# A change to a kernel

A Trainium2 kernel in Tile. Each change is traced through the code before it is run; then its result is given, and at the end why.

## The inputs

From the reference program:

~~~python
D_MODEL = 2048
BATCH = 1
SEQ = 512
DEPTH = 2
N_MIXERS = 4
HEAD_DIM = 128
N_HEADS = D_MODEL // HEAD_DIM
N_KV_HEADS = 4
GROUP = N_HEADS // N_KV_HEADS
INNER = N_HEADS * HEAD_DIM
KV_WIDTH = N_KV_HEADS * HEAD_DIM
IDX_HEADS = 16
IDX_DIM = 64
DSA_TOPK = 256
MOBA_BLOCK = 256
MOBA_TOPK = 3
RET_HEADS = 8
RET_QK_DIM = D_MODEL // RET_HEADS
RET_V_DIM = 2 * RET_QK_DIM
RET_INNER = RET_HEADS * RET_V_DIM
RET_CHUNK = 128
Q_BLOCK = 128
ROPE_THETA = 10000.0
EPS = 1e-6
NEG = -1e30
A_WIDTHS = (INNER, KV_WIDTH, KV_WIDTH, INNER, IDX_HEADS * IDX_DIM, IDX_DIM, IDX_HEADS)
B_WIDTHS = (INNER, KV_WIDTH, KV_WIDTH, INNER)
C_WIDTHS = (RET_HEADS * RET_QK_DIM, RET_HEADS * RET_QK_DIM, RET_INNER, RET_INNER)
D_WIDTHS = (INNER, INNER, INNER, INNER, N_HEADS)
kernel_name = "hybrid_dsa_moba_retnet_fox_trunk"
_drawn_inputs = setup_inputs
def setup_inputs(seed: int = 0) -> dict:
    key = jax.random.key(seed)
    ks = jax.random.split(key, 21)
    nA, nB, nC, nD = (n_layers_of(m) for m in range(N_MIXERS))
    def dense(k, shape, fan_in):
        return jax.random.normal(k, shape, jnp.float32) * fan_in ** -0.5
    def gain(k, shape):
        return 1.0 + 0.02 * jax.random.normal(k, shape, jnp.float32)
    return {
        'x': jax.random.normal(ks[0], (BATCH, SEQ, D_MODEL), jnp.float32),
        'a_norm': gain(ks[1], (nA, D_MODEL)),
        'a_w_in': dense(ks[2], (nA, D_MODEL, sum(A_WIDTHS)), D_MODEL),
        'a_q_norm': gain(ks[3], (nA, HEAD_DIM)),
        'a_k_norm': gain(ks[4], (nA, HEAD_DIM)),
        'a_w_out': dense(ks[5], (nA, INNER, D_MODEL), INNER),
        'b_norm': gain(ks[6], (nB, D_MODEL)),
        'b_w_in': dense(ks[7], (nB, D_MODEL, sum(B_WIDTHS)), D_MODEL),
        'b_q_norm': gain(ks[8], (nB, HEAD_DIM)),
        'b_k_norm': gain(ks[9], (nB, HEAD_DIM)),
        'b_w_out': dense(ks[10], (nB, INNER, D_MODEL), INNER),
        'c_norm': gain(ks[11], (nC, D_MODEL)),
        'c_w_in': dense(ks[12], (nC, D_MODEL, sum(C_WIDTHS)), D_MODEL),
        'c_gn': gain(ks[13], (nC, RET_INNER)),
        'c_w_out': dense(ks[14], (nC, RET_INNER, D_MODEL), RET_INNER),
        'd_norm': gain(ks[15], (nD, D_MODEL)),
        'd_w_in': dense(ks[16], (nD, D_MODEL, sum(D_WIDTHS)), D_MODEL),
        'd_f_bias': jax.random.uniform(ks[17], (nD, N_HEADS), jnp.float32, minval=1.0, maxval=4.0),
        'd_q_norm': gain(ks[18], (nD, HEAD_DIM)),
        'd_k_norm': gain(ks[19], (nD, HEAD_DIM)),
        'd_w_out': dense(ks[20], (nD, INNER, D_MODEL), INNER),
    }
def setup_inputs(seed=0):
    import zlib
    import numpy as np
    out = dict(_drawn_inputs(seed))
    spreads = {}
    factors = {'a_norm': 4.894,
     'a_q_norm': 8.0,
     'a_k_norm': 8.0,
     'b_norm': 8.0,
     'b_q_norm': 8.0,
     'b_k_norm': 8.0}
    for name, (base, spread) in spreads.items():
        noise = np.random.default_rng([zlib.crc32(name.encode()), seed]).standard_normal(out[name].shape)
        drawn = base * np.exp(spread * noise) if base else spread * noise
        out[name] = __import__('jax').numpy.asarray(drawn.astype(out[name].dtype))
    for name, factor in factors.items():
        out[name] = (out[name] * factor).astype(out[name].dtype)
    return out
~~~

## The kernel

This version passes the check below.

~~~python
from contextlib import ExitStack
import numpy as np
import concourse.bass as bass
import concourse.tile as tile
from concourse import mybir
from concourse.masks import make_identity
F32 = mybir.dt.float32
F32R = mybir.dt.float32r
BF = mybir.dt.bfloat16
AF = mybir.ActivationFunctionType
OP = mybir.AluOpType
PSUM = bass.MemoryType.PSUM
DRAM = bass.MemoryType.DRAM
P = 128
T = 512
D = 2048
KT = D // P
NQ = T // P
HEADS = 16
GROUP = 4
IDXH = 16
KEEP = 128
EPS = 1e-6
NEG = -1e30
GONE = -3e38
QOFF = {3: 0, 2: 512, 0: 896, 1: 1024}
KOFF = {0: 0, 1: 512, 3: 896, 2: 1024}
class Tile:
    def __init__(self, name, src, X, done, cols=P, t0=0, single=False):
        self.name, self.src, self.X, self.done, self.cols, self.t0 = name, src, X, done, cols, t0
        self.single = single
        self.raw = [None] * 4
        self.cut = [None] * 4
        self.z = None
class Paced:
    def __init__(self, engine, per_column):
        self.engine, self.per_column, self.until = engine, per_column, 0.0
    def __getattr__(self, name):
        f = getattr(self.engine, name)
        def issue(out, *args, **kw):
            n = int(np.prod(out.shape[1:])) if name != "max" else int(np.prod(args[0].shape[1:]))
            self.until += 0.07 + self.per_column * n
            return f(out, *args, **kw)
        return issue
    def slot(self, t):
        self.until = max(self.until, t)
class Layer:
    def __init__(self, L, w, wo, X, qg, kg):
        self.L, self.w, self.wo, self.X, self.qg, self.kg = L, w, wo, X, qg, kg
        self.q, self.sc, self.g, self.B, self.V, self.K = {}, {}, {}, {}, {}, {}
        self.qslot = {}
        self.head = 0
        self.slot = -10
        self.open = True
def build(tc, a):
    nc = tc.nc
    ctx = ExitStack()
    pool = lambda name, bufs=1, **k: ctx.enter_context(tc.tile_pool(name=name, bufs=bufs, **k))
    cp = pool("const")
    ap = pool("acts")
    bp = pool("branch")
    wp = pool("weights")
    kp = pool("work")
    dp = pool("dram", space=DRAM)
    pp = pool("psum", space=PSUM)
    ctx.enter_context(tc.manual_schedule())
    def t512(tag, name, dt=F32, bufs=None, p=None, cols=T):
        return (p or kp).tile([P, cols], dt, tag=tag, name=name, **({"bufs": bufs} if bufs else {}))
    def tmp(name):
        return t512("t", name, bufs=5)
    def small(tag, name, bufs=2):
        return kp.tile([P, NQ], F32, tag=tag, name=name, bufs=bufs)
    def ps(tag, name, bufs):
        return pp.tile([P, T], F32, tag=tag, name=name, bufs=bufs)
    pss = lambda name: ps("s", name, 3)
    psm = lambda name: ps("sm", name, 1)
    units = []
    hooks = {}
    fill = []
    now = [0]
    SPLIT = 2
    def later(k, f):
        hooks.setdefault(now[0] + k, []).append(f)
    def at(slot, f):
        hooks.setdefault(slot, []).append(f)
    SLOT, SPARE = 2.6, 0.5
    dve, gps = Paced(nc.vector, 1.05e-3), Paced(nc.gpsimd, 2.1e-3)
    loads = []
    def plan_loads():
        seen = {}
        for i, (t, q) in enumerate(units):
            key = (t.name, q if t.single else q // 2)
            if key not in seen:
                seen[key] = len(loads)
                loads.append([t, q, 1 if t.single else 2, i])
            loads[seen[key]][3] = i
    RAW = 3
    issued = [0]
    def load(upto, most=99):
        while most and issued[0] < len(loads) and (issued[0] < RAW or loads[issued[0] - RAW][3] <= upto):
            t, q, m, _ = loads[issued[0]]
            raw = wp.tile([P, 4 * m, t.cols], F32, tag="raw", name=f"raw_{t.name}_{q}", bufs=RAW)
            src = t.src.rearrange("p (k n) -> p k n", n=t.cols)
            nc.sync.dma_start(raw, src[:, 4 * q:4 * (q + m)])
            for k in range(m):
                t.raw[q + k] = raw[:, 4 * k:4 * k + 4]
            issued[0] += 1
            most -= 1
    def split(i):
        if i >= len(units):
            return
        t, q = units[i]
        hi = wp.tile([P, 4, t.cols], F32R, tag="whi", name=f"whi_{t.name}_{q}", bufs=3)
        lo = wp.tile([P, 4, t.cols], F32R, tag="wlo", name=f"wlo_{t.name}_{q}", bufs=3)
        r = t.raw[q]
        nc.scalar.copy(hi, r)
        eng = gps if fill else dve
        eng.tensor_tensor(lo, r, hi.bitcast(F32), op=OP.subtract)
        t.cut[q] = (hi, lo)
    def products(i):
        t, q = units[i]
        if q == 0:
            t.z = ps("pj", f"z_{t.name}", 3)
        hi, lo = t.cut[q]
        o = t.z[:t.cols, :T - t.t0]
        for k in range(4):
            kt = 4 * q + k
            xh, xl = (x[:, t.t0:] for x in t.X[kt])
            nc.tensor.matmul(o, lhsT=hi[:, k], rhs=xh, start=kt == 0, stop=False)
            nc.tensor.matmul(o, lhsT=hi[:, k], rhs=xl, start=False, stop=False)
            nc.tensor.matmul(o, lhsT=lo[:, k], rhs=xh, start=False, stop=kt == KT - 1)
        if q == 3:
            t.done(t.z)
    def add(t, quarters=range(4)):
        units.extend((t, q) for q in quarters)
    gains = cp.tile([P, 2 * KT + 4], F32, name="gains")
    ident = cp.tile([P, P], F32, name="ident")
    make_identity(nc, ident)
    ones = cp.tile([P, 1], F32, name="ones")
    dve.memset(ones, 1.0)
    ones_bf = cp.tile([P, 1], BF, name="ones_bf")
    dve.memset(ones_bf, 1.0)
    mhalf = cp.tile([P, NQ], F32, name="mhalf")
    dve.memset(mhalf, -0.5)
    cos = cp.tile([P, T], F32, name="cos")
    sin = cp.tile([P, T], F32, name="sin")
    mask = cp.tile([P, 1280], BF, name="mask")
    def colsum(sq, name):
        t = psm(name)
        for j in range(NQ):
            nc.tensor.matmul(t[:, j:j + 1], lhsT=sq[:, j * P:(j + 1) * P], rhs=ones, start=True, stop=True)
        return t[:, :NQ]
    def bcast(col, name):
        t = psm(name)
        for j in range(NQ):
            nc.tensor.transpose(t[:, j * P:(j + 1) * P], col[:, j:j + 1].to_broadcast([P, P]), ident)
        return t
    def cut_hi(hi, src):
        nc.scalar.copy(hi, src)
    def cut_lo(lo, src, hi):
        dve.tensor_tensor(lo, src, hi.bitcast(F32), op=OP.subtract)
    def layer_stats(Y, ssum):
        L = Y.L
        s = colsum(ssum, f"ss{L}")
        def columns():
            ms = small("ms", f"ms{L}", 1)
            dve.tensor_scalar(ms, s, 1.0 / D, EPS, op0=OP.mult, op1=OP.add)
            Y.rc = small("rc", f"rc{L}", 1)
            gps.tensor_tensor(Y.rc, ms, mhalf, op=OP.pow)
            Y.ce = small("ce", f"ce{L}", 1)
            dve.tensor_scalar(Y.ce, ms, EPS, None, op0=OP.mult)
            Y.cq = small("cq", f"cq{L}", 1)
            dve.tensor_scalar(Y.cq, ms, EPS * P, None, op0=OP.mult)
        def rows():
            b = bcast(Y.rc, f"rb{L}")
            def keep():
                Y.rstd = cp.tile([P, T], F32, tag="rstd", name=f"rstd{L}")
                nc.scalar.copy(Y.rstd, b)
            later(1, keep)
        later(1, columns)
        later(2, rows)
    def rope(z, g, name):
        t1 = tmp(f"t1_{name}")
        t2 = tmp(f"t2_{name}")
        dve.scalar_tensor_tensor(t1, z, g, cos, op0=OP.mult, op1=OP.mult)
        for o, i in ((0, 64), (64, 0)):
            dve.scalar_tensor_tensor(t2[o:o + 64], z[i:i + 64], g[i:i + 64], sin[i:i + 64],
                                           op0=OP.mult, op1=OP.mult)
        (dve if fill else gps).tensor_tensor(t1, t1, t2, op=OP.add)
        return t1
    def square(z, name):
        sq = t512("sq", f"sq_{name}", bufs=1)
        nc.scalar.activation(sq, z, AF.Square)
        return sq
    class Norm:
        def __init__(self, z, name):
            self.name = name
            self.sq = square(z, name)
            self.b = [t512(f"b{i}", f"b{i}_{name}", BF, bufs=1) for i in range(3)]
            nc.scalar.copy(self.b[0], self.sq)
        def middle(self):
            eng = dve if fill else gps
            eng.tensor_tensor(self.sq, self.sq, self.b[0], op=OP.subtract)
            nc.scalar.copy(self.b[1], self.sq)
            eng.tensor_tensor(self.b[2], self.sq, self.b[1], op=OP.subtract)
        def sums(self):
            t = psm(f"cs_{self.name}")
            for j in range(NQ):
                for i in range(3):
                    nc.tensor.matmul(t[:, j:j + 1], lhsT=self.b[i][:, j * P:(j + 1) * P], rhs=ones_bf,
                                     start=i == 0, stop=i == 2)
            return t[:, :NQ]
    def k_tile(Y, g):
        n = f"k{Y.L}_{g}"
        early = Y.L == 0 and g == 1
        v = Layer.__new__(Layer)
        def s1():
            v.n = Norm(v.z, n)
            v.r = rope(v.z, Y.kg, n)
        def s2():
            v.n.middle()
        def s2b():
            v.s = v.n.sums()
        def s3():
            u = small("u", f"u_{n}")
            dve.scalar_tensor_tensor(u, v.s, 1.0 / P, Y.ce, op0=OP.mult, op1=OP.add)
            v.rk = small("rk", f"rk_{n}", 1)
            gps.tensor_tensor(v.rk, u, mhalf, op=OP.pow)
        def s4():
            v.b = bcast(v.rk, f"b_{n}")
        def s5():
            dve.tensor_tensor(v.r, v.r, v.b, op=OP.mult)
            p, th, tl = (bp, "bh15", "bl15") if early else (kp, "kh", "kl")
            kh = t512(th, f"kh_{n}", F32R, p=p)
            kl = t512(tl, f"kl_{n}", F32R, p=p)
            cut_hi(kh, v.r)
            Y.K[g] = (kh, kl)
        def s6():
            cut_lo(Y.K[g][1], v.r, Y.K[g][0])
        def done(z):
            v.z = z
            for k, f in ((1, s1), (2, s2), (3, s2b), (4, s3), (5, s4), (6, s5), (7, s6)):
                later(k, f)
        add(Tile(n, Y.w[16 + g], Y.X, done))
    def v_tile(Y, g):
        n = f"v{Y.L}_{g}"
        early = Y.L == 0 and g == 1
        v = Layer.__new__(Layer)
        def s1():
            v.t = tmp(f"vt_{n}")
            dve.tensor_tensor(v.t, v.z, Y.rstd, op=OP.mult)
        def s2():
            v.p = psm(f"tv_{n}")
            for j in range(NQ):
                nc.tensor.transpose(v.p[:, j * P:(j + 1) * P], v.t[:, j * P:(j + 1) * P], ident)
        def s3():
            p, th, tl = (bp, "bh14", "bl14") if early else (kp, "vh", "vl")
            vh = t512(th, f"vh_{n}", F32R, p=p)
            vl = t512(tl, f"vl_{n}", F32R, p=p)
            cut_hi(vh, v.p)
            cut_lo(vl, v.p, vh)
            Y.V[g] = (vh, vl)
        def done(z):
            v.z = z
            for k, f in ((1, s1), (2, s2), (3, s3)):
                later(k, f)
        add(Tile(n, Y.w[20 + g], Y.X, done))
    def q_tile(Y, h):
        n = f"q{Y.L}_{h}"
        early = Y.L == 0 and h < 4
        v = Layer.__new__(Layer)
        def s1():
            v.n = Norm(v.z, n)
            v.r = rope(v.z, Y.qg, n)
        def s2b():
            v.s = v.n.sums()
        def s2():
            v.n.middle()
            p, th, tl = (bp, f"bh{9 - h}", f"bl{9 - h}") if early else (kp, "qh", "ql")
            qh = t512(th, f"qh_{n}", F32R, p=p)
            ql = t512(tl, f"ql_{n}", F32R, p=p)
            cut_hi(qh, v.r)
            cut_lo(ql, v.r, qh)
            Y.q[h] = (qh, ql)
        def s3():
            u = small("u", f"u_{n}")
            dve.tensor_tensor(u, v.s, Y.cq, op=OP.add)
            sc = small("sc", f"sc_{n}", 6)
            gps.tensor_tensor(sc, u, mhalf, op=OP.pow)
            Y.sc[h] = sc
        def done(z):
            v.z = z
            Y.qslot[h] = now[0]
            for k, f in ((1, s1), (2, s2), (3 + early, s2b), (4 + early, s3)):
                later(k, f)
        add(Tile(n, Y.w[h], Y.X, done))
    def g_tile(Y, h):
        n = f"g{Y.L}_{h}"
        early = Y.L == 0 and h < 4
        v = Layer.__new__(Layer)
        def s1():
            v.gz = tmp(f"gz_{n}")
            dve.tensor_tensor(v.gz, v.z, Y.rstd, op=OP.mult)
            v.th = tmp(f"th_{n}")
            nc.scalar.activation(v.th, v.gz, AF.Tanh, scale=0.5)
        def s2():
            if early:
                u = t512(f"b{'hl'[h % 2]}{11 - h // 2}", f"gu_{n}", p=bp)
            else:
                u = t512("gu", f"gu_{n}", bufs=2)
            dve.scalar_tensor_tensor(u, v.th, 1.0, v.gz, op0=OP.add, op1=OP.mult)
            Y.g[h] = u
        def done(z):
            v.z = z
            later(1, s1)
            later(2, s2)
        add(Tile(n, Y.w[24 + h], Y.X, done))
    QT = (3, 2, 0, 1)
    def attend(Y, h):
        n = f"{Y.L}_{h}"
        qh, ql = Y.q.pop(h)
        kh, kl = Y.K[h // GROUP]
        v = Layer.__new__(Layer)
        banks = [pss(f"s{i}_{n}") for i in range(3)]
        part = {qt: banks[QOFF[qt] // T][:, QOFF[qt] % T:QOFF[qt] % T + (qt + 1) * P] for qt in QT}
        for qt in QT:
            w = (qt + 1) * P
            tok = slice(qt * P, qt * P + P)
            nc.tensor.matmul(part[qt], lhsT=qh[:, tok], rhs=kh[:, :w], start=True, stop=False)
            nc.tensor.matmul(part[qt], lhsT=qh[:, tok], rhs=kl[:, :w], start=False, stop=False)
            nc.tensor.matmul(part[qt], lhsT=ql[:, tok], rhs=kh[:, :w], start=False, stop=True)
        def soft():
            v.S = t512("S", f"S{n}", cols=1280)
            v.sm = small("sm", f"sm{n}", 1)
            sc = Y.sc.pop(h)
            mx = small("mx", f"mx{n}", 1)
            nb = small("nb", f"nb{n}", 1)
            for qt in QT:
                off, w, c = QOFF[qt], (qt + 1) * P, slice(qt, qt + 1)
                s = v.S[:, off:off + w]
                dve.tensor_tensor_reduce(s, part[qt], mask[:, off:off + w], op0=OP.add, op1=OP.max,
                                               scale=1.0, scalar=GONE, accum_out=mx[:, c])
                dve.scalar_tensor_tensor(nb[:, c], mx[:, c], -1.0, sc[:, c], op0=OP.mult, op1=OP.mult)
                nc.scalar.activation(s, s, AF.Exp, bias=nb[:, c], scale=sc[:, c], accum_out=v.sm[:, c])
        def norm():
            ri = small("ri", f"ri{n}", 1)
            dve.reciprocal(ri, v.sm)
            for qt in QT:
                s = v.S[:, QOFF[qt]:QOFF[qt] + (qt + 1) * P]
                dve.tensor_scalar(s, s, ri[:, qt:qt + 1], None, op0=OP.mult)
        def turn():
            v.pb = [pss(f"p{i}_{n}") for i in range(3)]
            v.end = []
            for i, kts in enumerate(((0,), (1, 3), (2,))):
                end = 0
                for kt in kts:
                    for qt in range(kt, NQ):
                        c = KOFF[kt] % T + (qt - kt) * P
                        end = max(end, c + P)
                        nc.tensor.transpose(v.pb[i][:, c:c + P],
                                            v.S[:, QOFF[qt] + kt * P:QOFF[qt] + kt * P + P], ident)
                v.end.append(end)
        def cuts():
            v.ph = t512("ph", f"ph{n}", F32R, cols=1280)
            v.pl = t512("pl", f"pl{n}", F32R, cols=1280)
            for i in range(3):
                o = slice(T * i, T * i + v.end[i])
                cut_hi(v.ph[:, o], v.pb[i][:, :v.end[i]])
                cut_lo(v.pl[:, o], v.pb[i][:, :v.end[i]], v.ph[:, o])
        def pv():
            vh, vl = Y.V[h // GROUP]
            v.o = ps("o", f"o{n}", 1)
            for kt in range(NQ):
                w = T - kt * P
                c = KOFF[kt]
                key = slice(kt * P, kt * P + P)
                for i, (l, r) in enumerate(((vh, v.ph), (vh, v.pl), (vl, v.ph))):
                    nc.tensor.matmul(v.o[:, kt * P:], lhsT=l[:, key], rhs=r[:, c:c + w],
                                     start=kt == 0 and i == 0, stop=kt == NQ - 1 and i == 2)
        def gate():
            v.og = tmp(f"og{n}")
            dve.scalar_tensor_tensor(v.og, v.o, 0.5, Y.g.pop(h), op0=OP.mult, op1=OP.mult)
            bh = t512(f"bh{h}", f"bh{n}", F32R, p=bp)
            cut_hi(bh, v.og)
            bl = t512(f"bl{h}", f"bl{n}", F32R, p=bp)
            Y.B[h] = (bh, bl)
        def rest():
            cut_lo(Y.B[h][1], v.og, Y.B[h][0])
        for k, f in ((1, soft), (2, norm), (3, turn), (4, cuts), (5, pv), (6, gate), (7, rest)):
            later(k, f)
    def maybe_attend(Y):
        h = Y.head
        if h < HEADS and Y.open and h in Y.qslot and now[0] >= Y.qslot[h] + 4 and now[0] >= Y.slot + 4:
            Y.head, Y.slot = h + 1, now[0]
            attend(Y, h)
    def mixer_tiles(Y):
        for h in range(HEADS):
            if h % GROUP == 0:
                k_tile(Y, h // GROUP)
                v_tile(Y, h // GROUP)
            q_tile(Y, h)
            g_tile(Y, h)
    def out_tiles(Y, evac):
        ts = []
        for n in range(KT):
            ts.append(Tile(f"o{Y.L}_{n}", Y.wo[n], Y.B, lambda z, n=n: evac(n, z), single=n < 3))
        for t in ts[:3]:
            add(t, range(3))
        for t in ts[:3]:
            add(t, (3,))
        for t in ts[3:]:
            add(t)
    X0, X1 = {}, {}
    A = Layer(0, a["w_a"], a["w_ao"], X0, gains[:, 32:33], gains[:, 33:34])
    B = Layer(1, a["w_b"], a["w_bo"], X1, gains[:, 34:35], gains[:, 35:36])
    A.open = False
    xs = [t512(f"b{'hl'[kt % 2]}{kt // 2}", f"x{kt}", p=bp) for kt in range(KT)]
    def take(X, kt, x, g, L):
        xh = t512(f"xh{kt}", f"xh{L}_{kt}", F32R, p=ap)
        xl = t512(f"xl{kt}", f"xl{L}_{kt}", F32R, p=ap)
        nc.scalar.activation(xh, x, AF.Copy, scale=g)
        dve.scalar_tensor_tensor(xl, x, g, xh.bitcast(F32), op0=OP.mult, op1=OP.subtract)
        X[kt] = (xh, xl)
    ssum = t512("S", "ssum0", cols=1280)[:, :T]
    def x_square(kt):
        if kt == 0:
            nc.scalar.activation(ssum, xs[kt], AF.Square)
        else:
            sq = square(xs[kt], f"x{kt}")
            gps.tensor_tensor(ssum, ssum, sq, op=OP.add)
    cosi = t512("bh15", "cosi", p=bp)
    sini = t512("bl15", "sini", p=bp)
    KH = t512("bh14", "KH", F32R, p=bp)
    KL = t512("bl14", "KL", F32R, p=bp)
    wi = t512("bh13", "wi", p=bp)
    wc = t512("bl8", "wc", p=bp)[:, :NQ * IDXH].rearrange("p (j h) -> p j h", h=IDXH)
    acc = {qt: t512(tag, f"acc{qt}", p=bp) for qt, tag in ((1, "bl13"), (2, "bh12"), (3, "bl12"))}
    NI = T - P
    def key_tile():
        v = Layer.__new__(Layer)
        def s1():
            v.k2 = tmp("ki2")
            for o, i in ((0, 32), (32, 0)):
                nc.scalar.copy(v.k2[o:o + 32], v.z[i:i + 32])
            nc.scalar.copy(wi[:16], v.z[64:80])
            v.kr = tmp("kir")
            dve.tensor_tensor(v.kr[:64], v.z[:64], cosi[:64], op=OP.mult)
            dve.tensor_tensor(v.k2[:64], v.k2[:64], sini[:64], op=OP.mult)
            dve.tensor_tensor(v.kr[:64], v.kr[:64], v.k2[:64], op=OP.add)
        def s2():
            for o in (0, 64):
                nc.scalar.copy(KH[o:o + 64], v.kr[:64])
            v.t = psm("wt")
            for j in range(1, NQ):
                nc.tensor.transpose(v.t[:, 16 * j:16 * j + 16], wi[:16, j * P:(j + 1) * P], ident[:16, :16])
        def s3():
            for o in (0, 64):
                dve.tensor_tensor(KL[o:o + 64], v.kr[:64], KH[:64].bitcast(F32), op=OP.subtract)
            dve.tensor_copy(wc[:, 1:], v.t[:, 16:64].rearrange("p (j h) -> p j h", h=16))
        def done(z):
            v.z = z
            for k, f in ((1, s1), (2, s2), (3, s3)):
                later(k, f)
        return Tile("idx", a["w_idx"], X0, done, cols=80, single=True)
    def index_tile(j):
        v = Layer.__new__(Layer)
        def s1():
            v.sw = tmp(f"sw{j}")
            for o, i in ((0, 32), (32, 0), (64, 96), (96, 64)):
                nc.scalar.copy(v.sw[o:o + 32, :NI], v.z[i:i + 32, :NI])
            v.r = tmp(f"qir{j}")
            dve.tensor_tensor(v.r[:, :NI], v.z[:, :NI], cosi[:, P:], op=OP.mult)
        def s2():
            dve.tensor_tensor(v.sw[:, :NI], v.sw[:, :NI], sini[:, P:], op=OP.mult)
            gps.tensor_tensor(v.r[:, :NI], v.r[:, :NI], v.sw[:, :NI], op=OP.add)
        def s3():
            v.Q = []
            for b in range(2):
                s = slice(64 * b, 64 * b + 64)
                Q = t512(f"b{'hl'[b]}{11 - j % 2}", f"Q{2 * j + b}", F32R, p=bp)
                nc.scalar.copy(Q[s, :NI], v.r[s, :NI])
                v.Q.append(Q)
        def s4():
            for b in range(2):
                s = slice(64 * b, 64 * b + 64)
                o = slice(64 - 64 * b, 128 - 64 * b)
                dve.tensor_tensor(v.Q[b][o, :NI], v.r[s, :NI], v.Q[b][s, :NI].bitcast(F32),
                                        op=OP.subtract)
        def score(b):
            v.b = {}
            for qt in (3, 2, 1):
                w = (qt + 1) * P
                S = v.b[qt] = pss(f"is{2 * j + b}_{qt}")
                lt = v.Q[b][:, (qt - 1) * P:qt * P]
                nc.tensor.matmul(S[:, :w], lhsT=lt, rhs=KH[:, :w], start=True, stop=False)
                nc.tensor.matmul(S[:, :w], lhsT=lt, rhs=KL[:, :w], start=False, stop=True)
        def gather(b):
            h = 2 * j + b
            for qt in (3, 2, 1):
                w = (qt + 1) * P
                rel = tmp(f"rel{h}_{qt}")
                c = wc[:, qt, h:h + 1]
                nc.scalar.activation(rel[:, :w], v.b[qt][:, :w], AF.Relu)
                if h == 0:
                    dve.tensor_scalar(acc[qt][:, :w], rel[:, :w], c, None, op0=OP.mult)
                else:
                    dve.scalar_tensor_tensor(acc[qt][:, :w], rel[:, :w], c, acc[qt][:, :w],
                                                   op0=OP.mult, op1=OP.add)
        def done(z):
            v.z = z
            for k, f in ((1, s1), (2, s2), (3, s3), (4, s4), (6, lambda: score(0)),
                         (7, lambda: (gather(0), score(1))), (8, lambda: gather(1))):
                later(k, f)
            if j == IDXH // 2 - 1:
                later(8, scale)
        return Tile(f"qi{j}", a["w_a"][40 + j], X0, done, t0=P, single=j == 0)
    m8 = {}
    def scale():
        for qt in (1, 2, 3):
            m8[qt] = t512(f"b{'hlh'[qt - 1]}{5 - qt // 3}", f"m8_{qt}", p=bp)[:, :8]
        c = small("u", "rc2")
        dve.tensor_scalar(c, A.rc, 1.0 / 32, None, op0=OP.mult)
        for qt in (3, 2, 1):
            w = (qt + 1) * P
            s = acc[qt][:, :w]
            dve.scalar_tensor_tensor(c[:, qt:qt + 1], A.rc[:, qt:qt + 1], 1.0, c[:, qt:qt + 1],
                                           op0=OP.mult, op1=OP.mult)
            dve.scalar_tensor_tensor(s, s, c[:, qt:qt + 1], A.rstd[:, :w], op0=OP.mult, op1=OP.mult)
            d = acc[qt][:, qt * P:w]
            gps.affine_select(d, d, pattern=[[-1, P]], base=0, channel_multiplier=1,
                                    compare_op=OP.is_ge, fill=NEG)
        for r in range(KEEP // 8):
            for qt in (3, 2, 1):
                fill.append(lambda qt=qt: best(qt))
            for qt in (3, 2, 1):
                fill.append(lambda qt=qt: strike(qt))
        for qt in (3, 2, 1):
            fill.append(lambda qt=qt: to_mask(qt))
    def best(qt):
        dve.max(m8[qt], acc[qt][:, :(qt + 1) * P])
    def strike(qt):
        s = acc[qt][:, :(qt + 1) * P]
        dve.match_replace(s, m8[qt], s, GONE)
    def to_mask(qt):
        w = (qt + 1) * P
        dve.tensor_scalar(mask[:, QOFF[qt]:QOFF[qt] + w], acc[qt][:, :w], GONE / 2, NEG,
                                op0=OP.is_gt, op1=OP.mult)
        if qt == 1:
            A.open = True
    def causal(qt):
        w = (qt + 1) * P
        m = mask[:, QOFF[qt]:QOFF[qt] + w]
        nc.gpsimd.memset(m, 0.0)
        gps.affine_select(m, m, pattern=[[-1, w]], base=qt * P, channel_multiplier=1,
                                compare_op=OP.is_ge, fill=NEG)
    h1 = dp.tile([KT, P, T], F32, name="h1")
    ssum1 = []
    def residual(src, n, L):
        res = tmp(f"res{L}_{n}")
        nc.sync.dma_start(res, src[n])
        return res
    res = {}
    def evac0(n, z):
        def s1():
            r = res.pop((0, n))
            dve.tensor_tensor(r, z, r, op=OP.add)
            nc.sync.dma_start(h1[n], r)
            take(X1, n, r, gains[:, KT + n:KT + n + 1], 1)
            if n == 0:
                ssum1.append(t512("S", "ssum1", cols=1280)[:, :T])
                nc.scalar.activation(ssum1[0], r, AF.Square)
            else:
                sq = square(r, f"h{n}")
                gps.tensor_tensor(ssum1[0], ssum1[0], sq, op=OP.add)
        later(1, s1)
        if n == KT - 1:
            later(4, lambda: layer_stats(B, ssum1[0]))
    def evac1(n, z):
        def s1():
            r = res.pop((1, n))
            w = T // 2 if n == KT - 1 else T
            for c in range(0, T, w):
                dve.tensor_tensor(r[:, c:c + w], z[:, c:c + w], r[:, c:c + w], op=OP.add)
                nc.sync.dma_start(a["out"][n][:, c:c + w], r[:, c:c + w])
        later(1, s1)
    first = (key_tile(), index_tile(0))
    for q in range(4):
        for t in first:
            add(t, (q,))
    for j in range(1, IDXH // 2):
        add(index_tile(j))
    mixer_tiles(A)
    first_out = len(units)
    out_tiles(A, evac0)
    second = len(units)
    mixer_tiles(B)
    second_out = len(units)
    out_tiles(B, evac1)
    for L, start, src in ((0, first_out, a["xT"]), (1, second_out, h1)):
        for i in range(start, start + 4 * KT):
            t, q = units[i]
            if q == 2:
                n = int(t.name.split("_")[1])
                at(i, lambda n=n, L=L, src=src: res.__setitem__((L, n), residual(src, n, L)))
    for qt in (1, 2, 3):
        at(first_out + 20 + qt, lambda qt=qt: causal(qt))
    for kt in range(KT):
        at(9 + 7 * kt // 4, lambda kt=kt: x_square(kt))
    at(38, lambda: layer_stats(A, ssum))
    plan_loads()
    def load_x(q):
        for kt in range(4 * q, 4 * q + 4):
            nc.sync.dma_start(xs[kt], a["xT"][kt])
    def take_x(q):
        for kt in range(4 * q, 4 * q + 4):
            take(X0, kt, xs[kt], gains[:, kt:kt + 1], 0)
    idle = t512("bh9", "idle", BF, p=bp)
    dve.memset(idle, 0.0)
    cold = ps("o", "cold", 1)
    for _ in range(9):
        nc.tensor.matmul(cold, lhsT=idle[:, :P], rhs=idle, start=True, stop=True)
    load(-1, 1)
    nc.sync.dma_start(gains, a["gains"])
    load_x(0)
    load(-1, 2)
    load_x(1)
    causal(0)
    split(0)
    take_x(0)
    split(1)
    for i in range(len(units)):
        now[0] = i
        dve.slot(i * SLOT)
        gps.slot(i * SLOT)
        if i in (2, 4):
            take_x(i // 2 + 1)
        split(i + SPLIT)
        if i == 0:
            take_x(1)
        if i in (0, 1):
            load(i + SPLIT, 1)
            load_x(i + 2)
        load(i + SPLIT)
        if i == 1:
            for n, t in (("cosi", cosi), ("sini", sini), ("cos", cos), ("sin", sin)):
                nc.sync.dma_start(t, a[n])
        products(i)
        maybe_attend(A if i < second else B)
        pending = hooks.get(i, [])
        while pending:
            pending.pop(0)()
        while fill and dve.until < (i + 1) * SLOT - SPARE:
            fill.pop(0)()
    for i in sorted(k for k in hooks if k >= len(units)):
        now[0] = i
        maybe_attend(B)
        for f in hooks[i]:
            f()
    ctx.close()
def _rope_tables(d, copies):
    inv = 10000.0 ** (-np.arange(0, d, 2, dtype=np.float32) / np.float32(d))
    ang = np.arange(T, dtype=np.float32)[None, :] * inv.astype(np.float32)[:, None]
    c, s = np.cos(ang).astype(np.float32), np.sin(ang).astype(np.float32)
    cos = np.concatenate([c, c] * copies)
    by_source = np.concatenate([s, -s] * copies)
    by_target = np.concatenate([-s, s] * copies)
    return cos, by_source, by_target
def _tiles(w, width=P):
    k, n = w.shape
    return np.ascontiguousarray(
        w.reshape(k // P, P, n // width, width).transpose(2, 1, 0, 3)).reshape(n // width, P, (k // P) * width)
def kernel(**inputs):
    import concourse.bacc as bacc
    from concourse.bass_utils import run_bass_kernel_spmd
    i = {k: np.asarray(v) for k, v in inputs.items()}
    wa = i["a_w_in"][0]
    cos, sin, _ = _rope_tables(128, 1)
    cosi, _, sini = _rope_tables(64, 2)
    gains = np.concatenate([i["a_norm"][0].reshape(KT, P).T, i["b_norm"][0].reshape(KT, P).T,
                            i["a_q_norm"][0][:, None], i["a_k_norm"][0][:, None],
                            i["b_q_norm"][0][:, None], i["b_k_norm"][0][:, None]], axis=1)
    arrays = {
        "xT": np.ascontiguousarray(i["x"][0].T).reshape(KT, P, T),
        "gains": np.ascontiguousarray(gains),
        "w_a": _tiles(wa[:, :6144]),
        "w_idx": _tiles(wa[:, 6144:], 80)[0],
        "w_ao": _tiles(i["a_w_out"][0]),
        "w_b": _tiles(i["b_w_in"][0]),
        "w_bo": _tiles(i["b_w_out"][0]),
        "cos": cos, "sin": sin, "cosi": cosi, "sini": sini,
    }
    nc = bacc.Bacc("TRN2", target_bir_lowering=False, num_devices=1)
    a = {k: nc.dram_tensor(k, v.shape, mybir.dt.from_np(v.dtype), kind="ExternalInput").ap()
         for k, v in arrays.items()}
    a["out"] = nc.dram_tensor("out", (KT, P, T), F32, kind="ExternalOutput").ap()
    with tile.TileContext(nc) as tc:
        build(tc, a)
    r = run_bass_kernel_spmd(nc, [arrays], core_ids=[0])
    out = np.asarray(r.results[0]["out"])
    return np.ascontiguousarray(out.reshape(D, T).T).reshape(1, T, D)
~~~

## The check

Each version is built for the chip and then run in the instruction-level simulator with its race detector on. The run must end, and the outputs must be finite and agree with the reference within bounds. A version can fail by a data race, a semaphore race, a deadlock, NaN or inf, wrong values, a read of memory that it has not written, or a refusal by the build. The simulator fills memory that was never written with NaN and refuses most reads of bytes that still belong to an earlier tile. Tile gives a tile its slot at its first write; tiles of one tag take their slots in the order in which the code first writes them, while other ready work may be reordered; a deadlock over slots is found when the kernel is built.

## Change 1, to the kernel above

~~~diff
--- before.py
+++ after.py
@@ -23,8 +23,10 @@
 EPS = 1e-6
 NEG = -1e30
 GONE = -3e38
-QOFF = {3: 0, 2: 512, 0: 896, 1: 1024}
-KOFF = {0: 0, 1: 512, 3: 896, 2: 1024}
+BASE = {1: 0, 0: 2, 2: 3, 3: 6}
+QOFF = {qt: b * P for qt, b in BASE.items()}
+BANK = {3: (0, 0), 2: (1, 0), 0: (1, 384), 1: (2, 0)}
+BLK = 32
 class Tile:
     def __init__(self, name, src, X, done, cols=P, t0=0, single=False):
         self.name, self.src, self.X, self.done, self.cols, self.t0 = name, src, X, done, cols, t0
@@ -83,7 +85,7 @@
         hooks.setdefault(now[0] + k, []).append(f)
     def at(slot, f):
         hooks.setdefault(slot, []).append(f)
-    SLOT, SPARE = 2.6, 0.5
+    SLOT, SPARE, LAG = 2.6, 0.5, 0.4
     dve, gps = Paced(nc.vector, 1.05e-3), Paced(nc.gpsimd, 2.1e-3)
     loads = []
     def plan_loads():
@@ -114,7 +116,8 @@
         lo = wp.tile([P, 4, t.cols], F32R, tag="wlo", name=f"wlo_{t.name}_{q}", bufs=3)
         r = t.raw[q]
         nc.scalar.copy(hi, r)
-        eng = gps if fill else dve
+        behind = dve.until > (now[0] + LAG) * SLOT and gps.until < now[0] * SLOT + 0.5
+        eng = gps if fill or behind else dve
         eng.tensor_tensor(lo, r, hi.bitcast(F32), op=OP.subtract)
         t.cut[q] = (hi, lo)
     def products(i):
@@ -267,7 +270,7 @@
         add(Tile(n, Y.w[20 + g], Y.X, done))
     def q_tile(Y, h):
         n = f"q{Y.L}_{h}"
-        early = Y.L == 0 and h < 4
+        early = Y.L == 0 and h < 8
         v = Layer.__new__(Layer)
         def s1():
             v.n = Norm(v.z, n)
@@ -276,7 +279,7 @@
             v.s = v.n.sums()
         def s2():
             v.n.middle()
-            p, th, tl = (bp, f"bh{9 - h}", f"bl{9 - h}") if early else (kp, "qh", "ql")
+            p, th, tl = (bp, f"bh{9 - h % 4}", f"bl{9 - h % 4}") if early else (kp, "qh", "ql")
             qh = t512(th, f"qh_{n}", F32R, p=p)
             ql = t512(tl, f"ql_{n}", F32R, p=p)
             cut_hi(qh, v.r)
@@ -322,7 +325,7 @@
         kh, kl = Y.K[h // GROUP]
         v = Layer.__new__(Layer)
         banks = [pss(f"s{i}_{n}") for i in range(3)]
-        part = {qt: banks[QOFF[qt] // T][:, QOFF[qt] % T:QOFF[qt] % T + (qt + 1) * P] for qt in QT}
+        part = {qt: banks[b][:, c:c + (qt + 1) * P] for qt, (b, c) in BANK.items()}
         for qt in QT:
             w = (qt + 1) * P
             tok = slice(qt * P, qt * P + P)
@@ -346,37 +349,36 @@
             ri = small("ri", f"ri{n}", 1)
             dve.reciprocal(ri, v.sm)
             for qt in QT:
-                s = v.S[:, QOFF[qt]:QOFF[qt] + (qt + 1) * P]
-                dve.tensor_scalar(s, s, ri[:, qt:qt + 1], None, op0=OP.mult)
-        def turn():
-            v.pb = [pss(f"p{i}_{n}") for i in range(3)]
-            v.end = []
-            for i, kts in enumerate(((0,), (1, 3), (2,))):
-                end = 0
-                for kt in kts:
-                    for qt in range(kt, NQ):
-                        c = KOFF[kt] % T + (qt - kt) * P
-                        end = max(end, c + P)
-                        nc.tensor.transpose(v.pb[i][:, c:c + P],
-                                            v.S[:, QOFF[qt] + kt * P:QOFF[qt] + kt * P + P], ident)
-                v.end.append(end)
-        def cuts():
-            v.ph = t512("ph", f"ph{n}", F32R, cols=1280)
+                r = v.S[:, QOFF[qt]:QOFF[qt] + (qt + 1) * P]
+                nc.scalar.activation(r, r, AF.Copy, scale=ri[:, qt:qt + 1])
+            v.t = t512("ph", f"pt{n}", cols=1280)
+        def turn(lo, hi):
+            for m in range(lo, hi):
+                i, j = divmod(m, 4)
+                src = v.S[BLK * i:BLK * i + BLK].rearrange("p (t j a) -> p j t a", j=4, a=BLK)[:, j]
+                dst = v.t[BLK * j:BLK * j + BLK].rearrange("p (i t b) -> p i t b", i=4, b=BLK)[:, i]
+                dve.transpose(dst, src)
+        def cut():
+            v.ph = t512("S", f"ph{n}", F32R, cols=1280)
+            cut_hi(v.ph, v.t)
+        def cut2():
             v.pl = t512("pl", f"pl{n}", F32R, cols=1280)
-            for i in range(3):
-                o = slice(T * i, T * i + v.end[i])
-                cut_hi(v.ph[:, o], v.pb[i][:, :v.end[i]])
-                cut_lo(v.pl[:, o], v.pb[i][:, :v.end[i]], v.ph[:, o])
+            cut_lo(v.pl, v.t, v.ph)
         def pv():
             vh, vl = Y.V[h // GROUP]
             v.o = ps("o", f"o{n}", 1)
-            for kt in range(NQ):
-                w = T - kt * P
-                c = KOFF[kt]
+            o = v.o.rearrange("p (q i b) -> p q i b", q=NQ, b=BLK)
+            hi, lo = (x.rearrange("p (i t b) -> p t i b", i=4, b=BLK) for x in (v.ph, v.pl))
+            runs = ((0, slice(0, 3, 2), slice(BASE[0], BASE[2] + 1, 1)),
+                    (0, slice(1, 4, 2), slice(BASE[1], BASE[3] + 1, 6)),
+                    (1, slice(1, 4), slice(BASE[1] + 1, BASE[3] + 2, 3)),
+                    (2, slice(2, 4), slice(BASE[2] + 2, BASE[3] + 3, 3)),
+                    (3, slice(3, 4), slice(BASE[3] + 3, BASE[3] + 4)))
+            for m, (kt, q, t) in enumerate(runs):
                 key = slice(kt * P, kt * P + P)
-                for i, (l, r) in enumerate(((vh, v.ph), (vh, v.pl), (vl, v.ph))):
-                    nc.tensor.matmul(v.o[:, kt * P:], lhsT=l[:, key], rhs=r[:, c:c + w],
-                                     start=kt == 0 and i == 0, stop=kt == NQ - 1 and i == 2)
+                for c, (l, r) in enumerate(((vh, hi), (vh, lo), (vl, hi))):
+                    nc.tensor.matmul(o[:, q], lhsT=l[:, key], rhs=r[:, t],
+                                     start=m == 0 and c == 0, stop=m == 4 and c == 2)
         def gate():
             v.og = tmp(f"og{n}")
             dve.scalar_tensor_tensor(v.og, v.o, 0.5, Y.g.pop(h), op0=OP.mult, op1=OP.mult)
@@ -386,11 +388,12 @@
             Y.B[h] = (bh, bl)
         def rest():
             cut_lo(Y.B[h][1], v.og, Y.B[h][0])
-        for k, f in ((1, soft), (2, norm), (3, turn), (4, cuts), (5, pv), (6, gate), (7, rest)):
+        for k, f in ((1, soft), (2, norm), (2, lambda: turn(0, 5)), (3, lambda: turn(5, 10)),
+                     (4, lambda: turn(10, 16)), (5, cut), (6, cut2), (7, pv), (8, gate), (9, rest)):
             later(k, f)
     def maybe_attend(Y):
         h = Y.head
-        if h < HEADS and Y.open and h in Y.qslot and now[0] >= Y.qslot[h] + 4 and now[0] >= Y.slot + 4:
+        if h < HEADS and Y.open and h in Y.qslot and now[0] >= Y.qslot[h] + 4 and now[0] >= Y.slot + 7:
             Y.head, Y.slot = h + 1, now[0]
             attend(Y, h)
     def mixer_tiles(Y):
~~~

### Trace

1. The diff in order.
- `BASE`, `QOFF`, `BANK`, `BLK`: column order of `mask` and `v.S` changes; PSUM placement of scores is separated from it.
- `LAG` and `behind`: some `wlo` subtractions move from DVE to GpSimd.
- `q_tile`: `early` covers h < 8, with tags `bh9..bh6`, `bl9..bl6` reused by heads 4 to 7.
- `attend`: `part` comes from `BANK`; `norm` scales on ScalarE; `turn` uses 16 DVE transposes into `v.t` (tag `ph`); `v.ph` moves to tag `S`; `pv` has five runs.
- Hooks: `pv` +7, `gate` +8, `rest` +9 (were 5, 6, 7). `maybe_attend` spacing becomes 7 (was 4).

2. Layout. `QOFF` is {1: 0, 0: 256, 2: 384, 3: 768} with widths 256, 128, 384, 512, so [0, 1280) is tiled exactly. `causal`, `to_mask`, `soft` and `norm` all index through `QOFF`. `BANK` puts qt 3 in bank 0, qt 2 and qt 0 in bank 1 at columns 0–383 and 384–511, and qt 1 in bank 2. The qt 2 group ends before qt 0's `start=True` clears the bank's bits, so no partial sum is lost.

3. Does the transpose land correctly? For m = 0, i = j = 0: source columns t*128 + a, destination columns t*32 + b, ten 32×32 blocks. For m = 6, i = 1, j = 2: rows 32–63 of `v.S`, columns t*128 + 64 + a, go to rows 64–95 of `v.t` at 320 + t*32 + b. For m = 15 the destination is rows 96–127, columns 960–1279. Thus `v.t[32j+a, (i,t,b)]` holds query 32i+b against key 32j+a, and all of `v.t` is written. The Trainium skill gives VectorE a transpose by independent 32×32 blocks in SBUF, which is what this uses.

4. `pv` runs. kt 0: q {0, 2} with t {2, 3}; q {1, 3} with t {0, 6}. kt 1: q {1, 2, 3} with t {1, 4, 7}. kt 2: q {2, 3} with t {5, 8}. kt 3: q 3 with t 9. Every t equals `BASE[q] + kt`. Only the first matmul has `start`; the Trainium skill's PSUM page says it clears bits for the whole 2 KiB bank, so run 2's first product overwrites the untouched columns and later ones add. Values agree.

5. Single-buffer tags. `S`: `v.S` at +1, `v.ph` at +5, last read in `pv` at +7; the next head's `soft` is at least +8. `ph`: `v.t` from +2 to +6, next at +9. `pl`: +6 to +7, next +13. `ssum1` is first written at 206 or later. These close given the spacing.

6. The longer spacing moves consumers of `q`, `g`, K and V. When does layer A open? Units: 8 for idx and qi0, 28 for qi1–7, so `mixer_tiles(A)` begins at 36. qi7 finishes at 35, `scale` runs at 43. Paced DVE costs: 512 columns 0.6076, 384 columns 0.4732, 256 columns 0.3388. `fill` holds 99 entries repeating those three.
In slot 43 DVE has a split 0.608, gather 1.420, scale 1.707 and `u` 0.074: 3.81 of 2.6, leaving 1.21.
Afterwards fill runs while DVE is below 2.1 in the slot. Fixed work: 44 takes 0.61; 45, 0.61; 46, 1.22; then each q tile takes 2.43 and 1.82 (48/49, 56/57, 64/65, 72/73), and each g tile about 0.68 and 0.61 (52/53, 60/61, 68/69).

7. Entries completed by slot end: 44: 1; 45: 5; 46: 7; 47: 12; 48: 12; 49: 13; 50: 18; 51: 23; 52: 26; 53: 30; 54: 35; 55: 40; 56: 40; 57: 41; 58: 46; 59: 51; 60: 54; 61: 58; 62: 63; 63: 68; 64: 68; 65: 69; 66: 74; 67: 79; 68: 82; 69: 86; 70: 91; 71: 96; 72: 96; 73: 97; 74: 99. `to_mask(1)` sets `A.open` after slot 74's `maybe_attend`, so head 0 attends at 75, and heads 1 to 4 at 82, 89, 96, 103.

8. Do the early q tiles survive? Group 1 starts at 76: k 76–79, v 80–83, q4 84–87, g4 88–91, q5 92–95, g5 96–99, q6 100–103, g6 104–107, q7 108–111. q4 rewrites `bh9` at 89, and head 0 read it at 75; q5 at 97 after 82; q6 at 105 after 89; q7 at 113 after 96. Gate 6 writes `bh6` at 125, after head 7 attends at 124. In `qh`, q9 writes at 137 and head 8 attends at 131. These hold.

9. Do the `gu` tiles survive? `g_tile` keeps `early = Y.L == 0 and h < 4`, so heads 4 onward use `u = t512("gu", f"gu_{n}", bufs=2)`. Writes: g4 at 93, g5 at 101, g6 at 107 + 2 = 109. g6 is the third tile of two slots, so it needs g4 freed. g4's only reader is `Y.g.pop(h)` in `gate` of head 4, at 103 + 8 = 111. The wanted order is gate 4, then g6; the code issues g6's `dve.scalar_tensor_tensor(u, ...)` at 109 and gate 4's `dve.scalar_tensor_tensor(v.og, ...)` at 111, both on the vector queue. The build runs under `tc.manual_schedule()`. With the queue in code order, g6's write waits for a release held by an instruction behind it. Head 0 would have to attend by 73 to escape; step 7 gives 75, three entries short at slot 71 and with slot 72 filled by q3's rope. The replaced timing put gate 4 at 75 + 16 + 6 = 97.

10. Is the pattern repeated? g7 writes at 117 and needs g5, whose gate is at 110 + 8 = 118: the same cycle. g8 writes at 133, gate 6 at 125: clear.

11. Remaining places. V3 is rewritten at 166, pv of head 11 is at 162. Head 15 attends at 195, `rest` at 204, and the first product needing it is unit 205. In layer B attends are at least 8 apart and no gate backlog forms. The `behind` subtraction reads SBUF only, legal on GpSimd.

12. The arithmetic and layout hold up; the schedule does not. The certain fault under code-order issue is the slot cycle on `gu` between g6's write and head 4's gate, found while building. The remaining doubt is whether the builder lets gate 4 pass the blocked write; the printed lines do not show `manual_schedule`, but its name and the slot-by-slot pacing point to code order. The forecast is a deadlock.

Verdict before the run: it deadlocks (chance of passing: 22 in 100).

### Result

The version deadlocked.

~~~text
DeadlockException: Deadlock detected!
Tile gu_g0_6_3528 (needed by I-3529, InstTensorScalarPtr from kernel.py::45) is waiting for a slot of tag 'gu' of pool 'work' (bufs=2); all of that tag's slots are held by gu_g0_4_3004, gu_g0_5_3266.
Tile raw_k0_2_2_3581 (needed by I-3582, InstDMACopy from kernel.py::106) is waiting for a slot of tag 'raw' of pool 'weights' (bufs=3); all of that tag's slots are held by raw_g0_7_0_3389, raw_g0_7_2_3448, raw_k0_2_0_3512.
If the tiles on a line above must be live at the same time, raise bufs= for their tag or give some of them another tag.
  line 699, in kernel: with tile.TileContext(nc) as tc:
~~~

## Trying a fix

Steps 9 and 10 found this fault: `gu_g0_6_3528` waits while `gu_g0_4_3004` and `gu_g0_5_3266` hold both slots, and gate 4 stands behind that write. The `raw_k0_2_2_3581` line is likely its consequence. Heads 4 to 7 need storage outside `gu`.

~~~diff
--- before.py
+++ after.py
@@ -300,5 +300,5 @@
     def g_tile(Y, h):
         n = f"g{Y.L}_{h}"
-        early = Y.L == 0 and h < 4
+        early = Y.L == 0 and h < 8
         v = Layer.__new__(Layer)
         def s1():
@@ -309,5 +309,5 @@
         def s2():
             if early:
-                u = t512(f"b{'hl'[h % 2]}{11 - h // 2}", f"gu_{n}", p=bp)
+                u = t512(f"b{'hl'[h % 2]}{11 - h % 4 // 2}", f"gu_{n}", p=bp)
             else:
                 u = t512("gu", f"gu_{n}", bufs=2)
~~~

Heads 4 to 7 reuse `bh11`, `bl11`, `bh10`, `bl10` at 93, 101, 109, 117, after gates 0 to 3 at 83, 90, 97, 104. Their gates end at 132, before gates 10 and 11 write those tags at 155 and 163. In `gu`, g10 at 149 follows gate 8 at 139. No new tag or buffer adds space to a nearly full SBUF. A hidden fault in the transposed layout or the strided `pv` operands remains possible. Chance of passing: 84 in 100.

The patched version passed the check.

The pass confirms that the slot cycle is gone and that no later fault fails this check; it does not confirm each slot number, and the patched version was not run on a chip. The patch cures the fault for the check and gives up no part of the change. The forecast's "write those tags at 155 and 163" holds for `bh10` and `bh11` only: `rest` first writes `bl10` and `bl11` at 156 and 164.

## Why change 1 failed

The deciding rule comes from the account of Tile under "The check" and from the message: a tile takes its slot at its first write, and a third live tile of a tag with `bufs=2` needs one of the two freed.

The `gu` lines were safe before the change because spacing 4 and `gate` at +6 freed each tile before the write two heads later. The change left those lines alone and moved only their reader.

On a chip. The build stops while the instructions are being ordered, so no program exists and nothing reaches a chip.

The trace in hindsight. The verdict was right, and steps 6, 7 and 9 decided it: the opening after slot 74 puts head 4's gate behind head 6's write.

Step 12 left open whether the builder lets gate 4 pass the blocked write, a reading of the unprinted `manual_schedule`; the deadlock bears out that it does not. The failing run did not reach head 7's cycle of step 10. By count the patched version removes it too, since head 7's write comes after gate 3, and its pass agrees.

To carry over. When a change delays a tile's last read, or brings forward a later write of its tag, under a hand-written schedule, recompute for each limited tag the slot of write n + bufs against the slot of the last read of tile n. Include tags whose own lines the change leaves alone.
